# A change to a kernel

A Trainium2 kernel in Tile. Each change is traced through the code before it is run; then its result is given, and at the end why.

## The inputs

From the reference program:

~~~python
D_MODEL = 1024
BATCH = 1
SEQ = 512
DEPTH = 2
MIX_WIDTH = D_MODEL
HEAD_DIM = 64
ATTN_WIDTH = D_MODEL // 2
N_Q_HEADS = ATTN_WIDTH // HEAD_DIM
N_KV_HEADS = N_Q_HEADS // 4
KV_WIDTH = N_KV_HEADS * HEAD_DIM
WINDOW = 128
BLOCK = 128
ROPE_THETA = 500000.0
ROPE_DIM = HEAD_DIM // 4
CONV_WIDTH = D_MODEL // 4
CONV_K = 3
POOL_WIDTH = D_MODEL // 4
POOL_WINDOWS = (2, 4, 8, 16)
POOL_GROUP = POOL_WIDTH // len(POOL_WINDOWS)
IN_WIDTH = ATTN_WIDTH + 2 * KV_WIDTH + 3 * CONV_WIDTH + POOL_WIDTH
IN_SPLITS = (ATTN_WIDTH,
             ATTN_WIDTH + KV_WIDTH,
             ATTN_WIDTH + 2 * KV_WIDTH,
             ATTN_WIDTH + 2 * KV_WIDTH + CONV_WIDTH,
             ATTN_WIDTH + 2 * KV_WIDTH + 2 * CONV_WIDTH,
             ATTN_WIDTH + 2 * KV_WIDTH + 3 * CONV_WIDTH)
PEER_HEADS = 8
PEER_NKEYS = 128
PEER_EXPERTS = PEER_NKEYS * PEER_NKEYS
PEER_QDIM = 256
PEER_TOPK = 16
PEER_CHUNK = 128
EPS = 1e-6
MASK_VALUE = -1e30
_drawn_inputs = setup_inputs
def setup_inputs(seed: int = 0) -> dict:
    key = jax.random.key(seed)
    ks = jax.random.split(key, 20)
    L, D = DEPTH, D_MODEL
    def nrm(k, shape, scale):
        return jax.random.normal(k, shape, jnp.float32) * scale
    return {
        "x": nrm(ks[0], (BATCH, SEQ, D), 1.0),
        "c": nrm(ks[1], (BATCH, D), 1.0),
        "positions": jnp.arange(SEQ, dtype=jnp.int32)[None, :]
                     + jax.random.randint(ks[2], (BATCH, 1), 0, 1024, dtype=jnp.int32),
        "norm1_g": 1.0 + nrm(ks[3], (L, D), 0.02),
        "norm2_g": 1.0 + nrm(ks[4], (L, D), 0.02),
        "w_ada": nrm(ks[5], (L, D, 6 * D), 0.5 * D ** -0.5),
        "b_ada": nrm(ks[6], (L, 6 * D), 0.02),
        "w_in": nrm(ks[7], (L, D, IN_WIDTH), D ** -0.5),
        "q_norm_g": 1.0 + nrm(ks[8], (L, HEAD_DIM), 0.02),
        "k_norm_g": 1.0 + nrm(ks[9], (L, HEAD_DIM), 0.02),
        "attn_sink": nrm(ks[10], (L, N_Q_HEADS), 0.5),
        "conv_w": nrm(ks[11], (L, CONV_K, CONV_WIDTH), CONV_K ** -0.5),
        "pool_w": nrm(ks[12], (L, len(POOL_WINDOWS), POOL_GROUP, POOL_GROUP), POOL_GROUP ** -0.5),
        "pool_scale": 1.0 + nrm(ks[13], (L, POOL_WIDTH), 0.1),
        "w_out": nrm(ks[14], (L, MIX_WIDTH, D), MIX_WIDTH ** -0.5),
        "peer_wq": nrm(ks[15], (L, D, PEER_HEADS * PEER_QDIM), D ** -0.5),
        "peer_keys": nrm(ks[16], (L, 2, PEER_NKEYS, PEER_QDIM // 2), (PEER_QDIM // 2) ** -0.5),
        "peer_u": nrm(ks[17], (L, PEER_EXPERTS, D), D ** -0.5),
        "peer_v": nrm(ks[18], (L, PEER_EXPERTS, D), PEER_HEADS ** -0.5),
    }
def setup_inputs(seed=0):
    import zlib
    import numpy as np
    out = dict(_drawn_inputs(seed))
    spreads = {}
    factors = {'norm1_g': 4.555,
     'norm2_g': 37.896,
     'q_norm_g': 31.676,
     'k_norm_g': 33.056,
     'attn_sink': 8.0,
     'pool_scale': 8.0}
    for name, (base, spread) in spreads.items():
        noise = np.random.default_rng([zlib.crc32(name.encode()), seed]).standard_normal(out[name].shape)
        drawn = base * np.exp(spread * noise) if base else spread * noise
        out[name] = __import__('jax').numpy.asarray(drawn.astype(out[name].dtype))
    for name, factor in factors.items():
        out[name] = (out[name] * factor).astype(out[name].dtype)
    return out
~~~

## The kernel

This version passes the check below. Parts that the changes do not touch are left out, as marked.

~~~python
import math
from contextlib import ExitStack
import numpy as np
import concourse.bass as bass
import concourse.tile as tile
from concourse import mybir
from concourse.masks import make_identity
F32 = mybir.dt.float32
F32R = mybir.dt.float32r
F16 = mybir.dt.float16
BF16 = mybir.dt.bfloat16
I32 = mybir.dt.int32
U32 = mybir.dt.uint32
AF = mybir.ActivationFunctionType
ALU = mybir.AluOpType
AX = mybir.AxisListType
PSUM = bass.MemoryType.PSUM
DRAM = bass.MemoryType.DRAM
P = 128
D = 1024
NC = 8
S = 512
DEPTH = 2
NH = 8
NKEY = 128
TOPK = 16
NPAIR = NH * TOPK
DT = 384
NIN = 14
NCHUNK = 128
EPS = 1e-6
MASKV = -1e30
THETA = 500000.0
GSC = 16384.0
AHEAD = 56
TB = 32
IG = 4
WR = 5
POOL_WINDOWS = (2, 4, 8, 16)
C_SELA = 0
C_ROT = C_SELA + 5 * 32
C_ICNT = C_ROT + 128
C_SELB = C_ICNT + 1024
C_MIX = C_SELB + 5 * 128
C_MASK = C_MIX
C_INVF = C_MASK + 384
C_END = C_INVF + 1
# ... lines 48 to 63 left out
        hi = np.clip(t + w // 2, 0, S)
# ... lines 65 to 72 left out
class Build:
    def __init__(self, ctx, tc, A, out, depth=DEPTH):
        self.tc = tc
        self.nc = tc.nc
        self.A = A
        self.out = out
        self.depth = depth
        self.uid = 0
        ctx.enter_context(tc.manual_schedule())
        self.cp = ctx.enter_context(tc.tile_pool(name="cp", bufs=1))
        self.wp = ctx.enter_context(tc.tile_pool(name="wp", bufs=2))
        self.psA = ctx.enter_context(tc.tile_pool(name="psA", bufs=2, space=PSUM))
        self.dp = ctx.enter_context(tc.tile_pool(name="dramp", bufs=1, space=DRAM))
    def n(self, s):
        self.uid += 1
        return f"{s}_{self.uid}"
    def bankA(self):
        return self.psA.tile([P, 512], F32, tag="A", name=self.n("pa"))
    def bank(self, pool, tag, bufs):
        return pool.tile([P, 512], F32, tag=tag, name=self.n("pb"), bufs=bufs)
    def setup(self):
        nc, cp, A = self.nc, self.cp, self.A
        t = lambda shape, dt, nm: cp.tile(shape, dt, name=nm, tag=nm)
# ... lines 96 to 133 left out
        dg = self.wp.tile([P, NC, P], F32, tag="wr", name="dg", bufs=WR)
        for half in range(2):
# ... lines 136 to 141 left out
    def setup2(self, tp):
        nc, cp, A = self.nc, self.cp, self.A
        t = lambda shape, dt, nm: cp.tile(shape, dt, name=nm, tag=nm)
# ... lines 145 to 147 left out
        self.trig = self.dp.tile([2, P, S], F32, name="trig", tag="trig")
        tmp = lambda nm, w=S, dt=F32: tp.tile([P, w], dt, tag=nm, name=self.n(nm), bufs=1)
# ... lines 150 to 156 left out
        k = tmp("pr_")
        yield
        nc.vector.tensor_copy(self.maskb, mk)
        nc.vector.tensor_copy(ang, pi)
        nc.vector.tensor_scalar(ang, ang, invf[:, 0:1], None, ALU.mult)
        yield
        mag = 12582912.0
        two_pi = 2.0 * math.pi
# ... lines 165 to 167 left out
        for z, off in ((0, 0.0), (1, 0.25)):
# ... lines 169 to 171 left out
            nc.vector.tensor_scalar(k, k, -mag, None, ALU.add)
            yield
            nc.vector.scalar_tensor_tensor(r, k, -c1, ang, ALU.mult, ALU.add)
            nc.vector.scalar_tensor_tensor(r, k, -c2, r, ALU.mult, ALU.add)
            yield
            nc.vector.scalar_tensor_tensor(r, k, -c3, r, ALU.mult, ALU.add)
            if off:
# ... lines 179 to 181 left out
            nc.scalar.activation(r, r, AF.Sin)
            yield
        if self.depth > 1:
            nc.scalar.dma_start(self.trig.rearrange("z p t -> p z t"), self.trig_sb)
    def ada_load(self, l, part, c, w=None):
        if c == 0:
            self.modp[l, part] = self.cp.tile([P, NC], F32, name=f"mod{l}_{part}", tag=f"mod{l}_{part}")
        if w is None:
            w = self.wp.tile([P, D], F32, tag="wr", name=self.n("adaw"), bufs=WR)
        self.nc.sync.dma_start(w, self.A["w_ada"][l, part * NC + c])
        return w
    def ada_col(self, l, part, c, w=None, pool=False):
        nc = self.nc
        if w is None:
            w = self.ada_load(l, part, c)
        if pool:
            nc.gpsimd.tensor_tensor(w, w, self.cact, ALU.mult)
            return
        nc.vector.scalar_tensor_tensor(w, w, 1.0, self.cact, ALU.mult, ALU.mult,
                                       accum_out=self.modp[l, part][:, c:c + 1])
    def ada_fix(self, l, part, c0, c1):
        nc = self.nc
        m = self.modp[l, part][:, c0:c1]
        b = self.par["b_ada", l][:, part * NC + c0:part * NC + c1]
        nc.vector.tensor_tensor(m, m, b, ALU.add)
        if part in (1, 4):
            g = self.par["norm1" if part == 1 else "norm2", l][:, c0:c1]
            nc.vector.scalar_tensor_tensor(m, m, 1.0, g, ALU.add, ALU.mult)
    def ada(self, l, first=0):
        for part in range(first, 6):
            for c in range(NC):
                self.ada_col(l, part, c)
                if c == NC - 1:
                    self.ada_fix(l, part, 0, NC)
                    self.ready_parts.add((l, part))
                yield
    def stream_init(self, items):
        self.items = items
        self.pos = 0
        self.ready = []
        self.half = []
        self.raws = []
    def prep_raw(self):
        if self.pos < len(self.items):
            raw = self.wp.tile([P, D], F32, tag="wr", name=self.n("wr"), bufs=WR)
            self.nc.sync.dma_start(raw, self.items[self.pos])
            self.pos += 1
            self.raws.append(raw)
    def prep_hi(self, hi=None):
        if not self.raws:
            self.prep_raw()
        if not self.raws:
            return
        raw = self.raws.pop(0)
        if hi is None:
            hi = self.wp.tile([P, D], F32R, tag="wh", name=self.n("wh"), bufs=3)
        self.nc.scalar.copy(hi, raw)
        self.half.append((raw, hi))
    def prep_lo(self, eng=None, lo=None):
        if not self.half:
            return
        raw, hi = self.half.pop(0)
        if lo is None:
            lo = self.wp.tile([P, D], F32R, tag="wl", name=self.n("wl"), bufs=3)
        (eng or self.nc.vector).tensor_tensor(lo, raw, hi.bitcast(F32), ALU.subtract)
        self.ready.append((hi, lo))
    def prep(self, eng=None):
        while len(self.half) + len(self.ready) < 2 and (self.raws or self.pos < len(self.items)):
            self.prep_hi()
        if not self.ready:
            self.prep_lo(eng)
    def take(self, eng=None):
        self.prep(eng)
        return self.ready.pop(0)
    def mm(self, ps, w, hh, hl, width, cs, first, last):
        nc = self.nc
        hi, lo = w
        for c in cs:
            wh = hi[:, c * P:(c + 1) * P]
            wl = lo[:, c * P:(c + 1) * P]
            nc.tensor.matmul(ps[:, :width], wh, hh[c][:, :width], start=c == first, stop=False)
            nc.tensor.matmul(ps[:, :width], wh, hl[c][:, :width], start=False, stop=False)
            nc.tensor.matmul(ps[:, :width], wl, hh[c][:, :width], start=False, stop=c == last)
    def chunk(self, ps, hh, hl, width, eng=None):
        w = self.take(eng)
        self.prep_hi()
        self.prep_lo(eng)
        self.mm(ps, w, hh, hl, width, range(NC), 0, NC - 1)
    def chunk_multi(self, pss, hh, hl, step, eng=None, spare=None):
        n = len(pss)
        while len(self.half) + len(self.ready) < n:
            self.prep_hi()
        while len(self.ready) < n:
            self.prep_lo(eng)
        ws = [self.ready.pop(0) for _ in range(n)]
        for c in range(NC):
            step(c)
            for ps, w in zip(pss, ws):
                self.mm(ps, w, hh, hl, S, [c], 0, NC - 1)
            if c == (3 if n < 3 else 5):
                hi, lo = spare or (None, None)
                self.prep_hi(hi)
                self.prep_lo(eng, lo)
    def tables(self):
        self.nc.scalar.preload_act_table_set("natural_log_exp_and_others")
    def rsqrt(self, alloc, ms, rows, out, eps=False):
# ... lines 288 to 302 left out
        for h in cut:
            nc.vector.scalar_tensor_tensor(r[:, h], a[:, h], 1.5, r[:, h], ALU.add, ALU.mult)
        return r
    def norm_eps(self, sq):
        self.nc.vector.tensor_scalar(sq, sq, EPS * NC, None, ALU.add)
    def norm_sum(self, ms, sq, first, last):
        self.nc.tensor.matmul(ms, self.onesD, sq, start=first, stop=last)
    def warm(self, ps, n):
        for _ in range(n):
            self.nc.tensor.matmul(ps, self.iota, self.iota4.rearrange("p a b -> p (a b)"), start=True, stop=True)
    def norm_apply(self, alloc, x, l, which):
# ... lines 314 to 316 left out
        def low(c, tmp):
            nc.vector.scalar_tensor_tensor(hl[:, c], tmp, sh[:, c:c + 1], hh[:, c].bitcast(F32),
                                           ALU.add, ALU.subtract)
        prev = None
        for c in range(NC):
# ... lines 322 to 324 left out
            if prev is not None:
                low(c - 1, prev)
                yield
            prev = tmp
        low(NC - 1, prev)
        yield
    def mixer(self, l, ada):
        nc, tc, A, x = self.nc, self.tc, self.A, self.x
        hh, hl, hc, lc = self.hh, self.hl, self.hc, self.lc
        with tc.tile_pool(name=f"mix{l}", bufs=1) as mp, \
                tc.tile_pool(name=f"mixps{l}", bufs=4, space=PSUM) as psm:
# ... lines 336 to 338 left out
            t = lambda shape, dt, nm, **k: mp.tile(shape, dt, tag=nm, name=self.n(nm), **k)
# ... lines 340 to 347 left out
            self.rot = cst[:, C_ROT:C_ROT + 128]
            self.icnt = cst[:, C_ICNT:C_ICNT + 1024].rearrange("p (c t) -> p c t", c=2)
            self.selB = cst[0:32, C_SELB:C_SELB + 640].rearrange("p (i m) -> p i m", i=5)
            trig = t([P, 2, S], F32, "trig")
# ... lines 352 to 379 left out
            if l == 0:
# ... lines 381 to 387 left out
                def col_load():
                    k = loaded[0]
                    if k < 2 * NC:
                        loaded[0] += 1
                        self.ada_load(0, k % 2, k // 2, slot(k))
                def col_use():
                    k = used[0]
                    if k < 2 * NC:
                        used[0] += 1
                        self.ada_col(0, k % 2, k // 2, slot(k), k % 2 == 0)
                def fix(c):
                    w = slot(2 * c)
                    nc.scalar.activation(w, w, AF.Copy, accum_out=self.modp[0, 0][:, c:c + 1])
                    for part in range(2):
                        self.ada_fix(0, part, c, c + 1)
                    while loaded[0] < 2 * NC and loaded[0] - (7 if loaded[0] < 13 else 6) <= 2 * c + 1:
                        col_load()
# ... lines 405 to 425 left out
                for k in range(2):
                    self.prep_hi()
                    self.prep_lo(nc.gpsimd)
                for k in range(2):
                    col_use()
                next(ap1)
                for k in range(2):
                    col_use()
                def step(c):
                    nonlocal pre
                    if c + 2 < NC:
                        fix(c + 2)
                    next(ap1, None)
                    for k in range(2):
                        col_use()
                    if c == 5:
                        pre = self.setup2(mp)
                        next(pre)
                        pre = self.stepper(pre)
                        loads()
            else:
                for k in range(2):
                    self.prep_raw()
                loads()
                step = lambda c: next(ap1, None)
            bg = self.stepper(ada)
            msq = bankC()
            sqs = {}
            def qk_raw(i, ps):
                sqs[i] = tmp_()
                if i % 2:
                    nc.scalar.activation(sqs[i], ps, AF.Square)
                nc.vector.tensor_copy(qk[:, i], ps)
                if i % 2 == 0:
                    nc.scalar.activation(sqs[i], ps, AF.Square)
            def qk_ms(i):
                nc.tensor.matmul(msq[:32], self.selA[:, i], sqs[i], start=i == 0, stop=i == 4)
            n0 = 3 if l == 0 else 2
            pss = [self.bankA(), self.bankA()] + ([bankB()] if l == 0 else [])
            self.chunk_multi(pss, hc, lc, step, nc.gpsimd, spare)
            next(ap1, None)
            for i in range(n0):
                qk_raw(i, pss[i])
            self.prep_hi()
            pre(1)
            todo = list(range(n0))
# ... lines 472 to 488 left out
                                    qkg[:, 1:2].broadcast_to([32, 4, P]), ALU.mult)
            r = self.rsqrt(tmp_, msq[:32], 32, t([P, S], F32, "rqk"), True)
            pre(9)
            self.tables()
            def pool_in(c):
                ps = self.bankA()
                self.chunk(ps, hc, lc, S, None if c else nc.gpsimd)
                u = t([P, S + 16], F32, "pu", bufs=2)
                nc.gpsimd.memset(u, 0.0)
                nc.scalar.copy(u[:, 8:8 + S], ps)
                s2 = t([P, S + 16], F32, "ps2", bufs=1)
                s4 = t([P, S + 16], F32, "ps4", bufs=1)
                g = nc.gpsimd
                g.tensor_tensor(s2[:, 1:528], u[:, 0:527], u[:, 1:528], ALU.add)
                g.tensor_tensor(s4[:, 2:527], s2[:, 1:526], s2[:, 3:528], ALU.add)
                dst = t([P, S], F32, "pm", bufs=2)
                if c == 0:
                    g.tensor_tensor(dst[0:64], s2[0:64, 8:520], self.icnt[0:64, 0], ALU.mult)
                    g.tensor_tensor(dst[64:128], s4[64:128, 8:520], self.icnt[64:128, 0], ALU.mult)
                else:
                    s8 = t([P, S + 16], F32, "ps2", bufs=1)
                    s16 = t([P, S + 16], F32, "ps4", bufs=1)
                    g.tensor_tensor(s8[:, 4:525], s4[:, 2:523], s4[:, 6:527], ALU.add)
                    g.tensor_tensor(s16[64:128, 8:520], s8[64:128, 4:516], s8[64:128, 12:524], ALU.add)
                    g.tensor_tensor(dst[0:64], s8[0:64, 8:520], self.icnt[0:64, 1], ALU.mult)
                    g.tensor_tensor(dst[64:128], s16[64:128, 8:520], self.icnt[64:128, 1], ALU.mult)
                g.tensor_tensor(dst, dst, u[:, 8:520], ALU.subtract)
                return dst
            def pool_out(c, dst):
                ps = bankB()
                nc.tensor.matmul(ps, pw[:, c], dst, start=True, stop=True)
                nc.scalar.activation(ch[:, 2 + c], ps, AF.Copy, scale=psc[:, c:c + 1])
                nc.vector.scalar_tensor_tensor(cl[:, 2 + c], ps, psc[:, c:c + 1], ch[:, 2 + c].bitcast(F32),
                                               ALU.mult, ALU.subtract)
            def qk_norm(i):
                b = bankB()
                nc.tensor.matmul(b, gsel[:, i], r, start=True, stop=True)
                nc.vector.tensor_tensor(qk[:, i], qk[:, i], b, ALU.mult)
            def qk_rope(i):
                b = bankB()
                nc.tensor.matmul(b, self.rot, qk[:, i], start=True, stop=True)
                tmp = tmp_()
                nc.vector.tensor_tensor(tmp, b, self.sinT, ALU.mult)
                (nc.gpsimd if i > 1 else nc.vector).tensor_tensor(qk[:, i], qk[:, i], self.cosT, ALU.mult)
                nc.vector.tensor_tensor(qk[:, i], qk[:, i], tmp, ALU.add)
            us, convs = [], []
            def conv_gate(c):
                ps = self.bankA()
                self.chunk(ps, hc, lc, S)
                cc = t([P, S + 2], F32, "cc", bufs=2)
                nc.vector.memset(cc[:, 0:1], 0.0)
                nc.vector.memset(cc[:, S + 1:S + 2], 0.0)
                nc.scalar.copy(cc[:, 1:S + 1], ps)
                us.append(cc)
            def conv_mid(c):
                ps = self.bankA()
                self.chunk(ps, hc, lc, S)
                u = us[c]
                nc.vector.tensor_tensor(u[:, 1:S + 1], ps, u[:, 1:S + 1], ALU.mult)
                y = t([P, S], F32, "cy", bufs=2)
                nc.vector.tensor_scalar(y, u[:, 1:S + 1], convw[:, c, 1:2], None, ALU.mult)
                nc.vector.scalar_tensor_tensor(y, u[:, 0:S], convw[:, c, 0:1], y, ALU.mult, ALU.add)
                nc.vector.scalar_tensor_tensor(y, u[:, 2:S + 2], convw[:, c, 2:3], y, ALU.mult, ALU.add)
                convs.append(y)
            def conv_out(c):
                ps = self.bankA()
                self.chunk(ps, hc, lc, S)
                conv_end(c, ps)
            def conv_end(c, ps):
                y = convs[c]
                nc.vector.tensor_tensor(y, y, ps, ALU.mult)
                nc.scalar.copy(ch[:, c], y)
                nc.vector.tensor_tensor(cl[:, c], y, ch[:, c].bitcast(F32), ALU.subtract)
            pm0 = pool_in(0)
            bg(2)
# ... lines 564 to 591 left out
            def span(n_):
                k0, k1 = max(n_ - 1, 0), min(n_ + 2, 4)
                return k0, k1, (k1 - k0) * P
            def att_scores(n_, jp):
                k0, k1, w = span(n_)
# ... lines 597 to 623 left out
            def att_norm(n_, pr, sm, es):
                w = span(n_)[2]
                nc.vector.tensor_tensor(sm, sm, es, ALU.add)
                nc.vector.reciprocal(sm, sm)
                for j in range(4):
                    if j < 2:
                        nc.vector.tensor_scalar(pr[:, j, :w], pr[:, j, :w], sm[:, j:j + 1], None, ALU.mult)
                    else:
                        nc.scalar.activation(pr[:, j, :w], pr[:, j, :w], AF.Copy, scale=sm[:, j:j + 1])
            def att_turn(n_, pr):
                pts = []
                for kb in range(span(n_)[2] // P):
                    b = bankE() if kb == 1 else self.bankA()
                    for j in range(4):
                        nc.tensor.transpose(b[:, j * P:(j + 1) * P], pr[:, j, kb * P:(kb + 1) * P], self.ident)
                    pt = t([P, 512], F32, "pt", bufs=3)
                    (nc.scalar.copy if kb == 1 else nc.vector.tensor_copy)(pt, b)
                    pts.append(pt)
                return pts
            def att_out(n_, jp, pts, av):
                k0 = span(n_)[0]
                for kb, pt in enumerate(pts):
                    pt4 = pt.rearrange("p (j g q) -> p j g q", j=2, g=2)
                    for g in range(2):
                        pb = g * 64
                        nc.tensor.matmul(av[pb:pb + 64, jp * 256:(jp + 1) * 256].rearrange("p (j q) -> p j q", j=2),
                                         v[:, k0 + kb, pb:pb + 64], pt4[:, :, g],
                                         start=kb == 0, stop=kb == len(pts) - 1)
# ... lines 652 to 662 left out
            cat_l = lc[0:4] + [cl[:, c] for c in range(4)]
            av, wo, pso, late = None, [], [], None
            for idx, (n_, jp) in enumerate(order):
                pts = att_turn(n_, att.pop(idx)[0])
                if late:
                    late()
                    late = None
                if idx < 7:
                    att_norm(order[idx + 1][0], *att[idx + 1])
# ... lines 672 to 681 left out
                if jp == 1:
                    dst = hh[:, 0:4, n_ * P:(n_ + 1) * P]
                    av4 = av.rearrange("p (a b) -> p a b", a=4)
                    def late(dst=dst, av4=av4, n_=n_):
                        nc.vector.tensor_copy(dst, av4)
                        nc.vector.tensor_tensor(hl[:, 0:4, n_ * P:(n_ + 1) * P], av4, dst.bitcast(F32),
                                                ALU.subtract)
            late()
            g1 = self.modp[l, 2]
            ms = bankC()
            for c in range(NC):
                if c < 2:
                    ps = pso[c]
                    if c == 0:
                        self.prep_lo(nc.gpsimd)
                    self.mm(ps, wo[c], cat_h, cat_l, S, range(4), 4, 3)
                    if c == 0:
                        self.prep_hi()
                else:
                    ps = self.bankA()
# ... lines 702 to 707 left out
                if c == 0:
                    sqsum = sq
                    self.norm_eps(sq)
                elif c < NC - 1:
                    nc.gpsimd.tensor_tensor(sqsum, sqsum, sq, ALU.add)
                bg(1)
# ... lines 714 to 716 left out
            self.rsqrt(tmp_, ms, P, self.rn)
            while (l, 4) not in self.ready_parts:
                next(ada)
    def peer(self, l, bg, bg2):
        nc, tc, A, x = self.nc, self.tc, self.A, self.x
        hh, hl, hc, lc = self.hh, self.hl, self.hc, self.lc
        Gd = self.dp.tile([DT // TB, P, NCHUNK, TB], F32, name=f"Gd{l}", tag="Gd")
        pss = [self.bankA(), self.bankA()]
        with tc.tile_pool(name=f"nrm{l}", bufs=1) as npool:
            alloc = lambda: npool.tile([P, S], F32, tag="tmp", name=self.n("tmp"), bufs=4)
            ap2 = self.norm_apply(alloc, x, l, 2)
            self.chunk_multi(pss, hc, lc, lambda c: next(ap2), nc.gpsimd)
            self.prep_hi()
            next(ap2, None)
        with ExitStack() as ctx:
            pp = ctx.enter_context(tc.tile_pool(name=f"peer{l}", bufs=1))
            t = lambda shape, dt, nm, **k: pp.tile(shape, dt, tag=nm, name=self.n(nm), **k)
            htok = t([P, D], F32, "htok")
            eidx = t([P, NPAIR], I32, "eidx")
            gate3 = t([P, NPAIR], F32, "gate3")
            gelu_q = []
            done = [0]
            Sd = self.dp.tile([AHEAD, P, DT], F32, name=f"Sd{l}", tag="Sd")
            def do_A(eng=None):
                i = done[0]
                done[0] += 1
                ps = self.bankA()
                self.chunk(ps, hc, lc, DT, eng)
                ga = t([P, DT], F32, "ga", bufs=4)
                nc.scalar.activation(ga, ps[:, :DT], AF.Gelu)
                if i < AHEAD:
                    nc.scalar.dma_start(Sd[i], ga)
                else:
                    gelu_q.append(ga)
            with ExitStack() as c2:
                psk = c2.enter_context(tc.tile_pool(name=f"pks{l}", bufs=6, space=PSUM))
                bankB = lambda: self.bank(psk, "B", 6)
                kp = c2.enter_context(tc.tile_pool(name=f"topk{l}", bufs=1))
                u = lambda shape, dt, nm, **k: kp.tile(shape, dt, tag=nm, name=self.n(nm), **k)
                c4 = c2.enter_context(ExitStack())
                tk = c4.enter_context(tc.tile_pool(name=f"tk{l}", bufs=1))
                tu = lambda shape, dt, nm, **k: tk.tile(shape, dt, tag=nm, name=self.n(nm), **k)
                gates = u([P, 4, NH * TOPK], F32, "ge")
                V = tu([P, 2, 4, NH, TOPK], F32, "V")
                I = tu([P, 2, 4, NH, TOPK], U32, "I")
                T = tu([P, 4, NH, TOPK], F32, "T")
                Pi = tu([P, 4, NH, TOPK], U32, "Pi")
                with ExitStack() as c3:
                    sp = c3.enter_context(tc.tile_pool(name=f"stg1_{l}", bufs=1))
                    su = lambda shape, dt, nm, **k: sp.tile(shape, dt, tag=nm, name=self.n(nm), **k)
                    keys = su([P, 2, P], F32, "keys")
                    nc.sync.dma_start(keys, A["peer_keys"][l])
                    def scores(h, hf, q):
                        b = bankB()
                        for tt in range(4):
                            nc.tensor.matmul(b[:, tt * P:(tt + 1) * P], q[:, tt * P:(tt + 1) * P], keys[:, hf],
                                             start=True, stop=True)
                        s = su([P, S], F32, "s", bufs=3)
                        nc.scalar.copy(s, b)
                        self.top16([(V[:, hf, tt, h], I[:, hf, tt, h], s[:, tt * P:(tt + 1) * P])
                                    for tt in range(4)])
                    def pairs(h):
                        self.pairs16(su, V[:, :, :, h], T[:, :, h], Pi[:, :, h],
                                     nc.gpsimd if h < NH - 1 else nc.vector)
                    def gate_exp():
                        e = gates.rearrange("p t (a b) -> p (t a) b", a=NH)
                        T4 = T.rearrange("p t a b -> p (t a) b")
                        nc.vector.tensor_tensor(e, T4, T4[:, :, 0:1].broadcast_to([P, 4 * NH, TOPK]), ALU.subtract)
                        nc.scalar.activation(e, e, AF.Exp)
                    h3 = su([P, NC, P], F32, "h3")
                    nc.vector.tensor_tensor(h3, hh[:, :, DT:].bitcast(F32), hl[:, :, DT:].bitcast(F32), ALU.add)
                    pend = None
                    for h in range(NH):
                        for hf in range(2):
# ... lines 791 to 797 left out
                            if pend:
                                scores(*pend)
                                if hf == 1 and h > 0:
                                    pairs(h - 1)
                            pend = (h, hf, q)
                            if h == 1 and hf == 0:
                                for half in range(2):
                                    b = bankB()
                                    for j in range(4):
                                        nc.tensor.transpose(b[:, j * P:(j + 1) * P], h3[:, half * 4 + j], self.ident)
                                    nc.scalar.copy(htok[:, half * 512:(half + 1) * 512], b)
                    do_A(nc.gpsimd)
                    scores(*pend)
                    do_A(nc.gpsimd)
                    pairs(NH - 1)
                    for _ in range(2):
                        do_A()
                    gate_exp()
                    for _ in range(2):
                        do_A()
                If, ab = self.slots(u, tu, I, gates, Pi)
                c4.close()
                lk = c2.enter_context(tc.tile_pool(name=f"lk{l}", bufs=1))
                u = lambda shape, dt, nm, **k: lk.tile(shape, dt, tag=nm, name=self.n(nm), **k)
                ohp = c2.enter_context(tc.tile_pool(name=f"oh{l}", bufs=3))
                gst = c2.enter_context(tc.tile_pool(name=f"gst{l}", bufs=2))
                clk = [0.0, 0.0]
                def fill(dve, pe=0.0):
                    clk[0] += dve
                    clk[1] += pe
                    while clk[1] + 2.0 < clk[0] and done[0] < AHEAD - 5:
                        do_A()
                        clk[0] += 1.25
                        clk[1] += 4.2
                ops = {}
                def operands(tt, ii, jj):
                    gate = gates[:, tt]
                    if tt == 3:
                        ef = u([P, NPAIR], F32, "ef")
                        nc.vector.tensor_scalar(ef, ii, float(NKEY), float(l * NKEY * NKEY), ALU.mult, ALU.add)
                        nc.vector.tensor_tensor(ef, ef, jj, ALU.add)
                        nc.vector.tensor_copy(eidx, ef)
                        nc.vector.tensor_copy(gate3, gate)
                        return None
                    b = bankB()
                    for z, src in enumerate((ii, jj, gate)):
                        nc.tensor.transpose(b[:, z * P:(z + 1) * P], src, self.ident)
                    ij = u([P, 2 * P, 4], F16, "ij", bufs=2)
                    nc.scalar.copy(ij, b[:, 0:256].unsqueeze(2).broadcast_to([P, 2 * P, 4]))
                    gg = u([P, 2, P, 4], F16, "gg", bufs=2)
                    gb = b[:, 256:384].unsqueeze(2).broadcast_to([P, P, 4])
                    nc.scalar.activation(gg[:, 0], gb, AF.Copy, scale=GSC)
                    ops[tt] = ij.rearrange("p (z t) r -> p z t r", z=2), gg
                    return lambda: nc.vector.scalar_tensor_tensor(gg[:, 1], gb, GSC, gg[:, 0],
                                                                  ALU.mult, ALU.subtract)
                def onehots(tk_):
                    ij, gg = ops[tk_ // P]
                    o = tk_ % P
                    shp = [P, 8, P // 4, 4]
                    bc = lambda v_: v_[:, o:o + 8].unsqueeze(2).broadcast_to(shp)
                    io = self.iota.rearrange("p (a b) -> p a b", b=4).unsqueeze(1).broadcast_to(shp)
                    oh = ohp.tile([P, 3] + shp[1:], F16, tag="oh", name=self.n("oh"))
                    oi = ohp.tile(shp, F16, tag="oi", name=self.n("oi"), bufs=1)
                    nc.vector.tensor_tensor(oh[:, 0], io, bc(ij[:, 1]), ALU.is_equal)
                    nc.vector.tensor_tensor(oi, io, bc(ij[:, 0]), ALU.is_equal)
                    nc.vector.tensor_tensor(oh[:, 1], oi, bc(gg[:, 0]), ALU.mult)
                    nc.vector.tensor_tensor(oh[:, 2], oi, bc(gg[:, 1]), ALU.mult)
                    return oh.rearrange("p z t a b -> p z t (a b)")
                r0 = self.lookup(u, ab, If, 0, 0)
                do_A()
                r1 = self.lookup(u, ab, If, 0, 1)
                do_A()
                do_A()
                operands(0, r0, r1)()
                do_A()
                oh = onehots(0)
                for g8 in range(DT // 8):
                    tt, z = divmod(g8, P // 8)
                    nxt = onehots(g8 * 8 + 8) if g8 + 1 < DT // 8 else None
                    if z in (3, 7):
                        ops[tt + 1, z] = self.lookup(u, ab, If, tt + 1, z // 4)
                        fill(5.5)
                    elif z == 11:
                        late = operands(tt + 1, ops[tt + 1, 3], ops[tt + 1, 7])
                    elif z == 12 and late:
                        late()
                    if g8 % (TB // 8) == 0:
                        stg = gst.tile([P, NCHUNK, TB], F32, tag="stg", name=self.n("stg"))
                    for g in range(2):
                        b = bankB()
                        for k in range(4):
                            w = b[:, k * P:(k + 1) * P]
                            t_ = g * 4 + k
                            nc.tensor.matmul(w, oh[:, 0, t_], oh[:, 1, t_], start=True, stop=False)
                            nc.tensor.matmul(w, oh[:, 0, t_], oh[:, 2, t_], start=False, stop=True)
                        o = (g8 * 8 + g * 4) % TB
                        nc.scalar.activation(stg.rearrange("p i t -> p t i")[:, o:o + 4],
                                             b.rearrange("p (t i) -> p t i", t=4), AF.Copy, scale=1.0 / GSC)
                    fill(2.9, 1.0)
                    if (g8 + 1) % (TB // 8) == 0:
                        nc.scalar.dma_start(Gd[g8 // (TB // 8)], stg)
                    oh = nxt
            yps = ctx.enter_context(tc.tile_pool(name=f"yps{l}", bufs=6, space=PSUM))
            ys = [[self.bank(yps, "Y", 6) for _ in range(2)] for _ in range(3)]
            dn = ctx.enter_context(tc.tile_pool(name=f"dense{l}", bufs=2))
            d_ = lambda shape, dt, nm, b=2: dn.tile(shape, dt, tag=nm, name=self.n(nm), bufs=b)
# ... lines 904 to 907 left out
            def vload(i):
                old = i < AHEAD
                if i % IG == 0:
                    gts[old] = d_([P, DT // TB, IG, TB], F32, f"gt{old}")
# ... lines 912 to 920 left out
                nc.scalar.copy(vh, vr)
                nc.vector.tensor_tensor(vl, vr, vh.bitcast(F32), ALU.subtract)
                return vh, vl, gts[old], ga
            def weights(ga, gt, i):
                nc.vector.tensor_tensor(ga.rearrange("p (b t) -> p b t", t=TB),
                                        ga.rearrange("p (b t) -> p b t", t=TB), gt[:, :, i % IG], ALU.mult)
                wh = d_([P, DT], F32R, "whi")
                wl = d_([P, DT], F32R, "wlo")
                nc.scalar.copy(wh, ga)
                yield
                nc.vector.tensor_tensor(wl, ga, wh.bitcast(F32), ALU.subtract)
                yield wh, wl
            def vmul(wh, wl, vh, vl, f, e):
                for tt in range(3):
                    a = wh[:, tt * P:(tt + 1) * P]
                    z = wl[:, tt * P:(tt + 1) * P]
                    y0, y1 = ys[tt]
                    nc.tensor.matmul(y0, a, vh[:, 0:512], start=f, stop=False)
                    nc.tensor.matmul(y1, a, vh[:, 512:1024], start=f, stop=False)
                    nc.tensor.matmul(y0, a, vl[:, 0:512], start=False, stop=False)
                    nc.tensor.matmul(y1, a, vl[:, 512:1024], start=False, stop=False)
                    nc.tensor.matmul(y0, z, vh[:, 0:512], start=False, stop=e)
                    nc.tensor.matmul(y1, z, vh[:, 512:1024], start=False, stop=e)
            def gather():
                KB = 8
                NB = NPAIR // KB
                wb = {}
                for bt in range(NB + 1):
                    if bt < NB:
                        dots = d_([P, KB], F32, "dots")
                    for k in range(KB):
                        if bt < NB:
                            kk = bt * KB + k
                            r = row()
                            nc.gpsimd.indirect_dma_start(
                                out=r, out_offset=None, in_=A["peer_u"],
                                in_offset=bass.IndirectOffsetOnAxis(ap=eidx[:, kk:kk + 1], axis=0))
                            yield
                            nc.vector.scalar_tensor_tensor(r, r, 1.0, htok, ALU.mult, ALU.mult,
                                                           accum_out=dots[:, k:k + 1])
# ... lines 961 to 1018 left out
            for hf in range(2):
                for tt in range(3):
                    (nc.scalar.copy if tt % 2 else nc.vector.tensor_copy)(
                        ytok[tt][:, hf * 512:(hf + 1) * 512], ys[tt][hf])
            g2 = self.modp[l, 5]
            last = l + 1 == self.depth
# ... lines 1025 to 1027 left out
            for c in range(NC):
                b = self.bankA() if c < 2 else self.bank(yps, "Y", 6)
                for tt in range(4):
                    nc.tensor.transpose(b[:, tt * P:(tt + 1) * P], ytok[tt][:, c * P:(c + 1) * P], self.ident)
                nc.vector.scalar_tensor_tensor(x[:, c], b, g2[:, c:c + 1], x[:, c], ALU.mult, ALU.add)
                if last:
# ... lines 1034 to 1040 left out
                nc.scalar.activation(sqs[c], x[:, c], AF.Square)
                if c % 2 and c < NC - 2:
                    nc.gpsimd.tensor_tensor(sqs[c], sqs[c], sqs[c - 1], ALU.add)
            if not last:
# ... lines 1045 to 1051 left out
    def top16(self, jobs):
        v = self.nc.vector
        for V, I, s in jobs:
            v.max(V[:, 0:8], s)
        for V, I, s in jobs:
            v.max_index(I[:, 0:8], V[:, 0:8], s)
        for V, I, s in jobs:
            v.match_replace(s, V[:, 0:8], s, -3.0e38)
        for V, I, s in jobs:
            v.max(V[:, 8:16], s)
        for V, I, s in jobs:
            v.max_index(I[:, 8:16], V[:, 8:16], s)
    def pairs16(self, u, V, T, Pi, eng):
        nc = self.nc
        v1, v2 = V[:, 0], V[:, 1]
        cand = u([P, 4, 64], F32, "cand", bufs=2)
        add = lambda o, a, b: eng.tensor_tensor(o, a, b, ALU.add)
        add(cand[:, :, 0:16], v2, v1[:, :, 0:1].broadcast_to([P, 4, 16]))
        add(cand[:, :, 16:24], v2[:, :, 0:8], v1[:, :, 1:2].broadcast_to([P, 4, 8]))
# ... lines 1071 to 1074 left out
        add(cand[:, :, 56:64], v1[:, :, 8:16], v2[:, :, 0:1].broadcast_to([P, 4, 8]))
        self.top16([(T[:, tt], Pi[:, tt], cand[:, tt]) for tt in range(4)])
    def slots(self, u, tu, I, e, Pi):
        nc = self.nc
        N4 = 4 * NPAIR
        If = u([P, 2, 4, NH, TOPK], F16, "If")
        nc.vector.tensor_copy(If.rearrange("p a b c d -> p (a b c d)"),
                              I.rearrange("p a b c d -> p (a b c d)"))
        pi = Pi.rearrange("p t a b -> p (t a b)").bitcast(I32)
        f = tu([P, 4, N4], F32, "f")
        sf, a, w, x1 = f[:, 0], f[:, 1], f[:, 2], f[:, 3]
        sh = tu([P, N4], I32, "sh")
        nc.vector.tensor_single_scalar(sh, pi, 2, ALU.logical_shift_right)
        nc.vector.tensor_copy(a, sh)
        nc.vector.tensor_single_scalar(sh, pi, 3, ALU.logical_shift_right)
        nc.vector.tensor_copy(w, sh)
        nc.vector.tensor_copy(sf, pi)
        nc.vector.tensor_scalar(a, a, -6.0, 0.0, ALU.add, ALU.max)
        nc.vector.scalar_tensor_tensor(a, w, -1.0, a, ALU.add, ALU.max)
        nc.vector.scalar_tensor_tensor(a, sf, -48.0, a, ALU.add, ALU.max)
        nc.vector.tensor_scalar(w, a, 4.0, 24.0, ALU.mult, ALU.add)
        nc.vector.tensor_scalar(x1, a, 8.0, 8.0, ALU.mult, ALU.add)
        nc.vector.tensor_tensor(w, w, x1, ALU.min)
        nc.vector.scalar_tensor_tensor(w, a, 16.0, w, ALU.mult, ALU.min)
        nc.vector.scalar_tensor_tensor(w, a, 48.0, w, ALU.add, ALU.min)
        ab = u([P, 2, 4, NH, TOPK], F16, "ab")
        nc.vector.tensor_copy(ab[:, 0].rearrange("p t a b -> p (t a b)"), a)
        nc.vector.tensor_tensor(ab[:, 1].rearrange("p t a b -> p (t a b)"), sf, w, ALU.subtract)
        e4 = e.rearrange("p t (a b) -> p (t a) b", a=NH)
        sm = tu([P, 4 * NH], F32, "gsm")
        nc.vector.tensor_reduce(sm, e4, AX.X, ALU.add)
        nc.vector.reciprocal(sm, sm)
        nc.vector.tensor_tensor(e4, e4, sm.unsqueeze(2).broadcast_to([P, 4 * NH, TOPK]), ALU.mult)
        return If, ab
    def lookup(self, u, ab, If, tt, z):
        nc = self.nc
        shp = [P, NH, TOPK, TOPK]
        rep = u(shp, F16, "rep", bufs=1)
        nc.scalar.copy(rep, If[:, z, tt].unsqueeze(3).broadcast_to(shp))
        oh = u(shp, F16, "soh", bufs=1)
        nc.vector.tensor_tensor(oh, self.iotaA.unsqueeze(1).broadcast_to(shp),
                                ab[:, z, tt].unsqueeze(2).broadcast_to(shp), ALU.is_equal)
        nc.vector.tensor_tensor(oh, oh, rep, ALU.mult)
        n = TOPK // 2
        while n > 1:
            nc.vector.tensor_tensor(oh[:, :, 0:n], oh[:, :, 0:n], oh[:, :, n:2 * n], ALU.add)
            n //= 2
        r = u([P, NPAIR], F32, f"sres{z}", bufs=2)
        nc.vector.tensor_tensor(r.rearrange("p (h k) -> p h k", h=NH), oh[:, :, 0], oh[:, :, 1], ALU.add)
        return r
    def run(self):
        A = self.A
        items = []
        for l in range(self.depth):
            items += [A["w_in"][l, i] for i in range(NIN)]
            items += [A["w_out"][l, i] for i in range(NC)]
            items += [A["peer_wq"][l, i] for i in range(16)]
            items += [A["peer_uT"][l, i] for i in range(NCHUNK)]
        self.stream_init(items)
        self.setup()
        ada = self.ada(0, 2)
        for l in range(self.depth):
            self.mixer(l, ada)
            nxt = self.ada(l + 1) if l + 1 < self.depth else iter(())
            self.peer(l, self.stepper(ada), self.stepper(nxt))
            ada = nxt
    @staticmethod
    def stepper(g):
        def bg(k):
            for _ in range(k):
                try:
                    next(g)
                except StopIteration:
                    return
        return bg
def layout(inp):
    f = lambda k: np.asarray(inp[k])
    L = DEPTH
# ... lines 1153 to 1158 left out
    def chunks(w):
        n = w.shape[-1] // P
        return np.ascontiguousarray(
            w.reshape(L, NC, P, n, P).transpose(0, 3, 2, 1, 4).reshape(L, n, P, NC * P))
    cvec = lambda w, n: np.ascontiguousarray(w.reshape(L, n, P).transpose(0, 2, 1))
# ... lines 1164 to 1185 left out
    o["consts"] = shape_constants()
    return o
def kernel(**inputs):
    import concourse.bacc as bacc
# ... lines 1190 to 1192 left out
    for name, a in layout(inputs).items():
        a = np.ascontiguousarray(a)
        arrays[f"in_{name}_dram"] = a
        A[name] = nc.dram_tensor(f"in_{name}_dram", a.shape, mybir.dt.from_np(a.dtype), kind="ExternalInput").ap()
    out = nc.dram_tensor("out_0_dram", (P, NC, S), F32, kind="ExternalOutput").ap()
    with tile.TileContext(nc) as tc:
        with ExitStack() as ctx:
            Build(ctx, tc, A, out).run()
    r = run_bass_kernel_spmd(nc, [arrays], core_ids=[0])
    y = np.asarray(r.results[0]["out_0_dram"])
    return np.ascontiguousarray(y.transpose(1, 0, 2).reshape(D, S).T)[None]
~~~

## The check

Each version is built for the chip and then run in the instruction-level simulator with its race detector on. The run must end, and the outputs must be finite and agree with the reference within bounds. A version can fail by a data race, a semaphore race, a deadlock, NaN or inf, wrong values, a read of memory that it has not written, or a refusal by the build. The simulator fills memory that was never written with NaN and refuses most reads of bytes that still belong to an earlier tile. Tile gives a tile its slot at its first write; tiles of one tag take their slots in the order in which the code first writes them, while other ready work may be reordered; a deadlock over slots is found when the kernel is built.

## Change 1, to the kernel above

~~~diff
--- before.py
+++ after.py
@@ -221,6 +221,7 @@
         self.ready = []
         self.half = []
         self.raws = []
+        self.deep = 1
     def prep_raw(self):
         if self.pos < len(self.items):
             raw = self.wp.tile([P, D], F32, tag="wr", name=self.n("wr"), bufs=WR)
@@ -234,7 +235,7 @@
             return
         raw = self.raws.pop(0)
         if hi is None:
-            hi = self.wp.tile([P, D], F32R, tag="wh", name=self.n("wh"), bufs=3)
+            hi = self.wp.tile([P, D], F32R, tag="wh", name=self.n("wh"), bufs=4)
         self.nc.scalar.copy(hi, raw)
         self.half.append((raw, hi))
     def prep_lo(self, eng=None, lo=None):
@@ -266,6 +267,9 @@
         w = self.take(eng)
         self.prep_hi()
         self.prep_lo(eng)
+        while self.deep > len(self.ready) and self.half:
+            self.prep_hi()
+            self.prep_lo(eng)
         self.mm(ps, w, hh, hl, width, range(NC), 0, NC - 1)
     def chunk_multi(self, pss, hh, hl, step, eng=None, spare=None):
         n = len(pss)
@@ -501,18 +505,18 @@
                 g = nc.gpsimd
                 g.tensor_tensor(s2[:, 1:528], u[:, 0:527], u[:, 1:528], ALU.add)
                 g.tensor_tensor(s4[:, 2:527], s2[:, 1:526], s2[:, 3:528], ALU.add)
-                dst = t([P, S], F32, "pm", bufs=2)
-                if c == 0:
-                    g.tensor_tensor(dst[0:64], s2[0:64, 8:520], self.icnt[0:64, 0], ALU.mult)
-                    g.tensor_tensor(dst[64:128], s4[64:128, 8:520], self.icnt[64:128, 0], ALU.mult)
-                else:
+                lo_, hi_ = s2, s4
+                if c:
                     s8 = t([P, S + 16], F32, "ps2", bufs=1)
                     s16 = t([P, S + 16], F32, "ps4", bufs=1)
                     g.tensor_tensor(s8[:, 4:525], s4[:, 2:523], s4[:, 6:527], ALU.add)
                     g.tensor_tensor(s16[64:128, 8:520], s8[64:128, 4:516], s8[64:128, 12:524], ALU.add)
-                    g.tensor_tensor(dst[0:64], s8[0:64, 8:520], self.icnt[0:64, 1], ALU.mult)
-                    g.tensor_tensor(dst[64:128], s16[64:128, 8:520], self.icnt[64:128, 1], ALU.mult)
-                g.tensor_tensor(dst, dst, u[:, 8:520], ALU.subtract)
+                    lo_, hi_ = s8, s16
+                mean = hi_[:, 8:520]
+                g.tensor_tensor(mean[0:64], lo_[0:64, 8:520], self.icnt[0:64, c], ALU.mult)
+                g.tensor_tensor(mean[64:128], mean[64:128], self.icnt[64:128, c], ALU.mult)
+                dst = u[:, 8:520]
+                g.tensor_tensor(dst, mean, dst, ALU.subtract)
                 return dst
             def pool_out(c, dst):
                 ps = bankB()
@@ -740,6 +744,7 @@
             def do_A(eng=None):
                 i = done[0]
                 done[0] += 1
+                self.deep = 2 if i < AHEAD else 1
                 ps = self.bankA()
                 self.chunk(ps, hc, lc, DT, eng)
                 ga = t([P, DT], F32, "ga", bufs=4)
@@ -815,7 +820,10 @@
                     gate_exp()
                     for _ in range(2):
                         do_A()
-                If, ab = self.slots(u, tu, I, gates, Pi)
+                sl = self.slots(u, tu, I, gates, Pi)
+                next(sl)
+                do_A()
+                If, ab = next(sl)
                 c4.close()
                 lk = c2.enter_context(tc.tile_pool(name=f"lk{l}", bufs=1))
                 u = lambda shape, dt, nm, **k: lk.tile(shape, dt, tag=nm, name=self.n(nm), **k)
@@ -863,10 +871,15 @@
                     nc.vector.tensor_tensor(oh[:, 1], oi, bc(gg[:, 0]), ALU.mult)
                     nc.vector.tensor_tensor(oh[:, 2], oi, bc(gg[:, 1]), ALU.mult)
                     return oh.rearrange("p z t a b -> p z t (a b)")
-                r0 = self.lookup(u, ab, If, 0, 0)
+                l0, l1 = (self.lookup(u, ab, If, 0, z) for z in range(2))
+                next(l0)
                 do_A()
-                r1 = self.lookup(u, ab, If, 0, 1)
+                next(l0)
+                r0 = next(l0)
+                next(l1)
                 do_A()
+                next(l1)
+                r1 = next(l1)
                 do_A()
                 operands(0, r0, r1)()
                 do_A()
@@ -874,11 +887,17 @@
                 for g8 in range(DT // 8):
                     tt, z = divmod(g8, P // 8)
                     nxt = onehots(g8 * 8 + 8) if g8 + 1 < DT // 8 else None
-                    if z in (3, 7):
-                        ops[tt + 1, z] = self.lookup(u, ab, If, tt + 1, z // 4)
-                        fill(5.5)
+                    if z in (2, 6):
+                        look = self.lookup(u, ab, If, tt + 1, z // 4)
+                        next(look)
+                    elif z in (3, 7):
+                        next(look)
+                        fill(2.5)
+                    elif z in (4, 8):
+                        ops[tt + 1, z] = next(look)
+                        fill(1.8)
                     elif z == 11:
-                        late = operands(tt + 1, ops[tt + 1, 3], ops[tt + 1, 7])
+                        late = operands(tt + 1, ops[tt + 1, 4], ops[tt + 1, 8])
                     elif z == 12 and late:
                         late()
                     if g8 % (TB // 8) == 0:
@@ -1097,6 +1116,7 @@
         nc.vector.tensor_tensor(w, w, x1, ALU.min)
         nc.vector.scalar_tensor_tensor(w, a, 16.0, w, ALU.mult, ALU.min)
         nc.vector.scalar_tensor_tensor(w, a, 48.0, w, ALU.add, ALU.min)
+        yield
         ab = u([P, 2, 4, NH, TOPK], F16, "ab")
         nc.vector.tensor_copy(ab[:, 0].rearrange("p t a b -> p (t a b)"), a)
         nc.vector.tensor_tensor(ab[:, 1].rearrange("p t a b -> p (t a b)"), sf, w, ALU.subtract)
@@ -1105,23 +1125,25 @@
         nc.vector.tensor_reduce(sm, e4, AX.X, ALU.add)
         nc.vector.reciprocal(sm, sm)
         nc.vector.tensor_tensor(e4, e4, sm.unsqueeze(2).broadcast_to([P, 4 * NH, TOPK]), ALU.mult)
-        return If, ab
+        yield If, ab
     def lookup(self, u, ab, If, tt, z):
         nc = self.nc
         shp = [P, NH, TOPK, TOPK]
         rep = u(shp, F16, "rep", bufs=1)
         nc.scalar.copy(rep, If[:, z, tt].unsqueeze(3).broadcast_to(shp))
+        yield
         oh = u(shp, F16, "soh", bufs=1)
         nc.vector.tensor_tensor(oh, self.iotaA.unsqueeze(1).broadcast_to(shp),
                                 ab[:, z, tt].unsqueeze(2).broadcast_to(shp), ALU.is_equal)
         nc.vector.tensor_tensor(oh, oh, rep, ALU.mult)
+        yield
         n = TOPK // 2
         while n > 1:
             nc.vector.tensor_tensor(oh[:, :, 0:n], oh[:, :, 0:n], oh[:, :, n:2 * n], ALU.add)
             n //= 2
         r = u([P, NPAIR], F32, f"sres{z}", bufs=2)
         nc.vector.tensor_tensor(r.rearrange("p (h k) -> p h k", h=NH), oh[:, :, 0], oh[:, :, 1], ALU.add)
-        return r
+        yield r
     def run(self):
         A = self.A
         items = []
~~~

### Trace

1. The hunks in order:
 - `stream_init` adds `self.deep = 1`.
 - Tag `wh` in pool `wp` goes from 3 to 4 slots of 4096 bytes per partition.
 - `chunk` gains a loop of `prep_hi`/`prep_lo` before `mm`, touching tags `wr`, `wh`, `wl`.
 - `pool_in` drops tag `pm` and puts the mean in the `ps4` tile and the result in the `pu` tile.
 - `do_A` sets `deep` to 2 below `AHEAD`, else 1.
 - `slots` becomes a generator with a `do_A()` between its halves.
 - `lookup` becomes a three-stage generator. The first two lookups and the `g8` loop drive it at z = 2/3/4 and 6/7/8, and the `ops` keys become 4 and 8.

2. `chunk` with deep 1. State is (ready, half). From (1,1), `take` gives (0,1), `prep_hi` (0,2), `prep_lo` (1,1). The loop tests 1 > 1 and does nothing. After `prep_lo`, `ready` can be 0 only if `half` was empty, and then `self.half` stops the loop. The layer 0 mixer and query chunks therefore behave as before.

3. `chunk` with deep 2, first `do_A`: does the prefetch need a slot held by the weights that `mm` has not read yet?
 - From (1,1) the usual steps give (1,1). The loop then runs once: (1,2), then (2,1).
 - Before `mm` is issued, the live `wh` tiles are w, two ready and one half: 4 of 4. The live `wl` tiles are w and two ready: 3 of 3.
 - The third `wl` takes the slot of the previous chunk's w, whose last reader is an already issued `mm`, so that wait points backward.
 - The next `do_A` starts at (2,1): pop (1,1), `prep_hi` (1,2), `prep_lo` (2,1). That is again 4 `wh` and 3 `wl`.
 - `wr` raws live in `half` reach two, against 5 slots.
 No cycle arises.

4. From `AHEAD` on, deep is 1 but the state stays (2,1), because each chunk pops one and readies one. The peak is still 4 and 3. At the end of the stream `prep_raw` finds nothing, `prep_hi` returns, `half` drains and the loop ends.

5. Layer 1 mixer: does the extra item overflow a tag?
 - It starts at (2,1) with two more raws from `prep_raw`, so 3 of 5 `wr` slots are held, and `ada_load` uses one at a time.
 - `chunk_multi` with two banks pops both: (0,1). At c == 3 it reaches (0,2) with two w held, 4 `wh`, then (1,1) with 3 `wl`. The following `prep_hi` gives (1,2).
 - Each `chunk` then goes (0,2), (0,3), (1,2): 4 `wh` at most, 2 `wl`.
 - The lines that fill `wo` are left out. If they use `take`, the first leaves (0,2). The second finds a sum of 2, readies one and leaves (0,1), the state the old code reaches. The printed `prep_lo(nc.gpsimd)` then makes a third `wl` beside `wo[0]` and `wo[1]`, which fits.

6. `pool_in`, c = 0. `u` is fully zeroed by `memset` and columns 8 to 519 are then copied in. `s4` is written in columns 2 to 526, so `mean` covers written bytes. `mean[0:64]` is overwritten from `s2[0:64, 8:520]`, and nothing later reads the old lower half. `mean[64:128]` is multiplied in place. `dst = mean - u` writes over `u` at identical addresses, element for element. These are 512-wide operands on matching partitions, and all are SBUF, so GpSimd may take them.

7. `pool_in`, c = 1. `s16` shares the single `ps4` slot with `s4`; the last reader of `s4` is the `s8` add, before the first write of `s16`. Only `s16[64:128]` is written by that add. Is `mean[0:64]` read unwritten? The line `g.tensor_tensor(mean[0:64], lo_[0:64, 8:520], ...)` writes it from `s8` before the subtraction reads it. `icnt[..., c]` selects the same row as the old constants.
 The Trainium skill's GPSIMD page warns that consecutive instructions do not synchronise its cores. Here every operand stays on its own partitions, so each core reads only what it wrote itself.

8. The returned `dst` is a view of `u`, so that tile now lives until the matmul in `pool_out`. Two calls draw two `pu` tiles and the tag has 2 buffers. The view is a contiguous run of 512 floats, a legal moving operand. Tile sees the matmul as an access of the `u` tile, so the subtraction is ordered before it.

9. `slots`: `next(sl)` runs through the last `w` minimum; `do_A` uses `wp`, `psA` and the `ga` tag of the older pool `pp`. The second `next` makes `ab` and `sm`, normalises the gates and yields the pair. `c4.close()` comes after every use of `tu` tiles. The generator was given the old `u` as its argument, so the later rebinding of `u` does not affect `If` or `ab`.

10. `lookup`: the generator expression passes z = 0 and 1 as call arguments, and unpacking creates both generators without running either. `l0` finishes its three stages before `l1` writes `rep`. In the loop for tt = 0: z = 2 writes `rep` with index 0, z = 3 computes `soh`, z = 4 stores `ops[1, 4]`; z = 6, 7, 8 do index 1 and store `ops[1, 8]`. z = 11 reads exactly those keys. At tt = 2 the same happens for token tile 3. Single-buffered `rep` and `soh` are never held by two lookups. `sres0` and `sres1` have 2 buffers each and keep their order.

11. `fill` pacing: the DVE total is 48 × 2.9 + 6 × 4.3 = 165.0 and the PE total 48. The loop fires while 50 + 4.2n < 165 + 1.25n, which is 39 times. With 11 earlier `do_A` calls, `done` is 50 after the loop, where the old pacing gave 10 + 41 = 51 under the cap. The dense loop that runs the remaining chunks is left out. Whether it counts by `done` or by a fixed lead is not printed, so this remains a risk rather than a finding.

12. Space: `wh` grows by 4096 bytes throughout, while the mixer loses `pm`, 2 × 2048 bytes, so the mixer is even. The peer phases gain 4 KiB, and their total cannot be formed because the rows of the gather and `vload` are left out.

13. Weighing: every printed place closes. The riskiest new access is the fourth `wh` and third `wl` written before `mm` reads w; `bufs=4` on `wh` and the state (2,1) fit it exactly. What remains is the dense loop meeting `done` = 50 and the unseen peer space. The forecast is that the version passes.

Verdict before the run: it passes the check (chance of passing: 76 in 100).

### Result

The version passed the check. It also gave the right result on a Trainium2 chip.

## Why change 1 passed

A near version was refused by the build:

~~~text
ValueError: Not enough space for pool "mix0" with 104.90625 kb per partition, max_allocated=0 in MemoryType.SB. There was 101.09375 kb per partition left
  Pool allocated at kernel.py:338
  line 1221, in kernel: with ExitStack() as ctx:
~~~

From that version to this one:

~~~diff
--- before.py
+++ after.py
@@ -506,16 +506,16 @@
                 g.tensor_tensor(s2[:, 1:528], u[:, 0:527], u[:, 1:528], ALU.add)
                 g.tensor_tensor(s4[:, 2:527], s2[:, 1:526], s2[:, 3:528], ALU.add)
-                dst = t([P, S], F32, "pm", bufs=2)
-                if c == 0:
-                    g.tensor_tensor(dst[0:64], s2[0:64, 8:520], self.icnt[0:64, 0], ALU.mult)
-                    g.tensor_tensor(dst[64:128], s4[64:128, 8:520], self.icnt[64:128, 0], ALU.mult)
-                else:
+                lo_, hi_ = s2, s4
+                if c:
                     s8 = t([P, S + 16], F32, "ps2", bufs=1)
                     s16 = t([P, S + 16], F32, "ps4", bufs=1)
                     g.tensor_tensor(s8[:, 4:525], s4[:, 2:523], s4[:, 6:527], ALU.add)
                     g.tensor_tensor(s16[64:128, 8:520], s8[64:128, 4:516], s8[64:128, 12:524], ALU.add)
-                    g.tensor_tensor(dst[0:64], s8[0:64, 8:520], self.icnt[0:64, 1], ALU.mult)
-                    g.tensor_tensor(dst[64:128], s16[64:128, 8:520], self.icnt[64:128, 1], ALU.mult)
-                g.tensor_tensor(dst, dst, u[:, 8:520], ALU.subtract)
+                    lo_, hi_ = s8, s16
+                mean = hi_[:, 8:520]
+                g.tensor_tensor(mean[0:64], lo_[0:64, 8:520], self.icnt[0:64, c], ALU.mult)
+                g.tensor_tensor(mean[64:128], mean[64:128], self.icnt[64:128, c], ALU.mult)
+                dst = u[:, 8:520]
+                g.tensor_tensor(dst, mean, dst, ALU.subtract)
                 return dst
             def pool_out(c, dst):
~~~

The place shown to be close to breaking is SBUF space in the layer 0 mixer. The version holds tag `wh` at `bufs=4`, one more slot of 4096 bytes per partition, while pool `mix0` is open.

The near version's message prints the margin: `mix0` needs 104.90625 kb per partition and 101.09375 is left, a shortfall of 3.8125. The lines that differ remove `dst = t([P, S], F32, "pm", bufs=2)`, two slots of 2048 bytes, 4 kb in all. By that count `mix0` needs 100.90625 and fits with 0.1875 kb, 192 bytes, to spare. The rule, that a pool must fit in what is left, comes from the message.

The replacement stays correct because `ps4` and `pu` hold the data instead. `g.tensor_tensor(mean[0:64], lo_[0:64, 8:520], self.icnt[0:64, c], ALU.mult)` fills the lower half before the full subtraction reads it, which matters for c = 1, where only `s16[64:128]` had been written. `dst = u[:, 8:520]` is overwritten at identical addresses, and tag `pu` has two buffers for the two calls, so both results can wait for `pool_out`.

The fourth `wh` slot is what the prefetch needs: with `deep` 2, w, two ready tiles and one half tile are live before `mm`.

The trace in hindsight. The forecast was right. Step 12 decided it, setting 4096 bytes for `wh` against 2 × 2048 for `pm`; step 13 then ranked slots and peer space above it, though the printed margin there is 192 bytes.

Step 7 is false in "each core reads only what it wrote itself". Cores count from the operand's start partition: the `s8` add starts at 0, so core 4 writes partitions 64 to 79, while the `s16` add starts at 64, so core 0 reads them. The full subtraction crosses cores likewise for both values of c; the `mean[64:128]` product does so for c = 0 alone, since for c = 1 it starts at 64 like the `s16` add. The order rests on Tile's dependence tracking and waits.

Step 5 on `wo`, step 11 on the dense loop and step 12 on peer space rested on left-out lines; the pass settles those doubts.

To carry over. When a change adds a buffer to a pool that stays open through every phase, compare its bytes with what the tightest inner pool gives up, and check that the bytes read from tiles reused to free that space are written before they are read.
